# A change to a kernel

A Trainium2 kernel in raw Bass. Each change is traced through the code before it is run; then its result is given, and at the end why.

## The inputs

From the reference program:

~~~python
D_MODEL = 1024
BATCH = 1
SEQ = 256
DEPTH = 1
CHUNK = 64
Q_BLOCK = 128
MIX_WIDTH = D_MODEL
POOL_WIDTH = MIX_WIDTH // 2
POOL_WINDOWS = (2, 4, 8, 16)
POOL_GROUPS = len(POOL_WINDOWS)
POOL_GROUP_DIM = POOL_WIDTH // POOL_GROUPS
ATTN_WIDTH = MIX_WIDTH - POOL_WIDTH
DIFF_HEAD_DIM = 64
V_HEAD_DIM = 2 * DIFF_HEAD_DIM
N_DIFF_HEADS = ATTN_WIDTH // V_HEAD_DIM
IN_WIDTH = POOL_WIDTH + 3 * ATTN_WIDTH
D_FF = 2816
CONV_WIDTH = 3
ROPE_THETA = 10000.0
EPS = 1e-6
D_MIX = 2 * D_MODEL
SSD_WIDTH = D_MIX // 2
SSD_HEAD_DIM = 64
SSD_HEADS = SSD_WIDTH // SSD_HEAD_DIM
SSD_GROUPS = 2
SSD_STATE = 128
SSD_CONV = 4
SSD_XBC = SSD_WIDTH + 2 * SSD_GROUPS * SSD_STATE
ML_WIDTH = D_MIX - SSD_WIDTH
ML_HEADS = 8
ML_HEAD_DIM = ML_WIDTH // ML_HEADS
ML_CONV = 4
IN_COLS = (SSD_WIDTH + SSD_XBC + SSD_HEADS) + (4 * ML_WIDTH + 2 * ML_HEADS)
MOE_GROUPS = 4
EXPERTS_PER_GROUP = 8
N_EXPERTS = MOE_GROUPS * EXPERTS_PER_GROUP
TOP_K = 2
D_EXPERT = D_MODEL // 2
STAB_INIT = -1e30
def setup_inputs(seed=0):
    out = dict(first_inputs(seed))
    for name, value in second_inputs(seed + 1).items():
        if name != "x":
            out[name + "_2"] = value
    return out
def setup_inputs(seed=0):
    import zlib
    import numpy as np
    out = dict(_drawn_inputs(seed))
    spreads = {}
    factors = {'lambda_k2': 4.926,
     'conv_b': 2.695,
     'ml_conv_b_2': 3.43,
     'ml_i_bias_2': 64.0,
     'ml_norm_w_2': 12.517,
     'router_e_b_2': 24.151,
     'norm_f_w_2': 8.023,
     'lambda_q1': 3.803,
     'ssd_conv_b_2': 4.544,
     'ssd_norm_w_2': 4.34,
     'norm2_w_2': 3.085,
     'router_g_b_2': 5.183}
    for name, (base, spread) in spreads.items():
        noise = np.random.default_rng([zlib.crc32(name.encode()), seed]).standard_normal(out[name].shape)
        drawn = base * np.exp(spread * noise) if base else spread * noise
        out[name] = __import__('jax').numpy.asarray(drawn.astype(out[name].dtype))
    for name, factor in factors.items():
        out[name] = (out[name] * factor).astype(out[name].dtype)
    return out
~~~

## The kernel

This version passes the check below. Parts that the changes do not touch are left out, as marked.

~~~python
from contextlib import ExitStack
import numpy as np
import concourse.bass as bass
from concourse import mybir
P = 128
T = 2
S = 256
D = 1024
ALU = mybir.AluOpType
ACT = mybir.ActivationFunctionType
F32 = mybir.dt.float32
F32R = mybir.dt.float32r
I32 = mybir.dt.int32
AX = mybir.AxisListType.X
EPS = 1e-6
# ... lines 16 to 53 left out
def constants():
# ... lines 55 to 82 left out
    return c, pool.reshape(P, 1536)
KS = 0.25 * 128 ** -0.5
NSC = 64 ** -0.5
NG = FF // 2
LEAST = 4
# ... lines 88 to 97 stand in the diff
V_ROUTE = numbered(["h2l", "ge2", "mm", "units", "dm", "gates"])
A_ROUTE = numbered(["h2h", "ge2", "dm"])
# ... lines 100 to 109 stand in the diff
FT0 = numbered([("up", g) for g in range(NG)] + [("xbc", c) for c in range(6)]
               + [(n, c) for c in range(4) for n in ("mq", "mk")])
CVT = numbered([("xbc", c, f) for c in range(6) for f in range(2)]
# ... lines 113 to 162 left out
        self.sem, self.n = sem, 0
    def up(self):
        self.n += 1
        return self.sem
def bc(ap, *shape):
    return ap.broadcast_to(list(shape))
def build(nc, a, out):
    ctx = ExitStack()
    with ctx:
        def sb(name, *shape, dt=F32):
            return ctx.enter_context(nc.sbuf_tensor(name, [P, *shape], dt))
        def sem(name):
            return ctx.enter_context(nc.semaphore("s_" + name))
# ... lines 176 to 178 left out
        HTH, HTL = sb("HTH", 8, S, dt=F32R), sb("HTL", 8, S, dt=F32R)
        MXH, MXL = sb("MXH", 8, S, dt=F32R), sb("MXL", 8, S, dt=F32R)
        wsh, wsl = sb("wsh", 288, dt=F32R), sb("wsl", 288, dt=F32R)
        cn = sb("cn", NCN)
        pt = sb("pt", NPT)
        br = sb("br", NBR)
        X = sb("X", T, D)
        H = sb("H", T, D)
        TMP = sb("TMP", 2, 512)
# ... lines 188 to 190 left out
        bank = [ctx.enter_context(nc.psum_tensor(f"bank{i}", [P, 512], F32)) for i in range(8)]
# ... lines 192 to 200 left out
        ident, slt, ux = const("ident", 128), const("slt", 128), const("ux", 384)
        def ptcol(name, i=0, n=1):
            return pt[:, PT[name] + i:PT[name] + i + n]
# ... lines 204 to 214 left out
        mx, nm, sums, rr = small(4), small(4), small(4), small(4)
        os_, orr = small(8), small(8)
# ... lines 217 to 226 left out
        ZZ, XBCT, XS, VV = big(0, T, D), big(2048, 12, S), big(5120, T, D), big(7168, T, D)
        pool_a = BIG[:, 9216:10752]
        pool_w = BIG[:, 10752:11264].rearrange("p (g c) -> p g c", g=4)
        ang, kk, kc = (XBCT[:, 0, 64 * i:64 * i + 64].rearrange("p (t f) -> p t f", t=T) for i in range(3))
# ... lines 231 to 243 left out
        OG = XBCT[:, 0:8, :].rearrange("p (t a) b -> p t (a b)", t=T)
# ... lines 245 to 249 left out
        YM = XS
# ... lines 251 to 280 left out
        XCH, XCL = ([v[:, 4 * i:4 * i + 4, :].rearrange("p a (b c) -> p (a b) c", c=128) for i in range(2)]
                    for v in (MXH, MXL))
        HIH, HIL = ([HTH[:, o + i:o + i + 1, :].rearrange("p a (b c) -> p (a b) c", c=128)
                     for i in range(2)] for o in (0, 2))
        SG = [cvf[:, i * 512:(i + 1) * 512] for i in range(2)]
# ... lines 286 to 299 stand in the diff
            return (0 if kind == "mq" else 8) + 2 * c + f, QKT[:, 4 * (c % 2) + (2 if kind == "mk" else 0) + f, :]
        d_x = [sem(f"d_x{t}") for t in range(T)]
        d_cn, d_cn2, d_pt, d_pos, d_br, d_pa, d_pw, d_gb, d_wsm, d_iota, d_wrt, d_gbf, d_out = (
# ... lines 303 to 305 left out
        p_used, p_cols, p_tok0, p_rt, p_score, p_pmean, p_pmix, p_prob, p_av, p_ft0, p_sp, p_spT, p_cb, p_xsT = (
# ... lines 307 to 310 left out
        a_wh, a_sq, a_h1, a_colh, a_rot, a_vcp, a_pcp, a_rtc, a_lam, a_ex, a_atc, a_pmc, a_pmh, a_osq, a_upi, a_sil, \
            a_uph = (sem("a_" + n) for n in ("wh", "sq", "h1", "colh", "rot", "vcp", "pcp", "rtc", "lam", "ex", "atc",
                                             "pmc", "pmh", "osq", "upi", "sil", "uph"))
        a_cvi, a_cvs, a_cth, a_whs, a_sptv, a_ln, a_aexp, a_zs, a_xsc, a_sege, a_vv, a_og, a_gsq, a_emx, a_stc, a_ogt, \
            a_nexp, a_csq = (sem("a_" + n) for n in ("cvi", "cvs", "cth", "whs", "sptv", "ln", "aexp", "zs", "xsc",
# ... lines 316 to 324 stand in the diff
                                                  "gz", "gn", "dd", "nmx", "sv", "ymd", "cen", "gh", "xa"))
        v_route, v_sel, v_xst, v_gm, v_xc, v_gs, v_hid, v_hil, v_yg, v_yl, v_fo = (
            sem("v_" + n) for n in ("route", "sel", "xst", "gm", "xc", "gs", "hid", "hil", "yg", "yl", "fo"))
# ... lines 328 to 330 left out
        def sync(e):
            def load_piece(i, src):
                if i >= RAW:
                    if is_whole(i - RAW):
                        e.wait_ge(p_used, i - RAW + 1)
                    else:
                        e.wait_ge(v_wl, splits_before(i - RAW) + 1)
                dst = raw[i % RAW][:, :].rearrange("p (k n) -> p k n", k=src.shape[1])
                e.dma_start(dst, src).then_inc(d_raw[i % RAW], 16)
# ... lines 340 to 392 left out
            for t in range(T):
                e.wait_ge(v_fo, t + 1)
                e.dma_start(out[t * P:(t + 1) * P, :], X[:, t, :]).then_inc(d_out, 16)
            e.wait_ge(d_out, 16 * T)
        def scalar(e):
            own = Count(own_a)
            def split(i):
# ... lines 400 to 402 left out
                e.activation(WH[i % HL][:, :], raw[i % RAW][:, :], ACT.Copy).then_inc(a_wh, 1)
# ... lines 404 to 408 left out
                    e.activation(cvf, X[:, t, :], ACT.Square, accum_out=ss[:, t:t + 1]).then_inc(a_sq, 1)
# ... lines 410 to 423 stand in the diff
                else:
                    e.wait_ge(p_used, piece + 1)
            e.dma_start(br[:, :], a["br"].partition_broadcast(P)).then_inc(d_br, 16)
            e.dma_start(pool_a, a["pool_a"]).then_inc(d_pa, 16)
# ... lines 428 to 434 stand in the diff
                e.wait_ge(v_ang, i + 1)
# ... lines 436 to 438 left out
            for t in range(T):
                evac("v", t, PI["v", 1])
                e.activation(VV[:, t, 0:512], bank[4 + t][:, :], ACT.Copy).then_inc(a_vcp, 1)
            for t in range(T):
                for c in range(2):
                    e.wait_ge(p_rt, 2 * t + c + 1)
                    e.activation(RT8[:, 4 * c:4 * c + 4, t * 128:(t + 1) * 128],
                                 bank[6 + c][:, :].rearrange("p (k s) -> p k s", k=4), ACT.Copy).then_inc(a_rtc, 1)
            e.wait_ge(v_lam, 1)
            e.activation(lm[:, 2:4], lm[:, 0:2], ACT.Exp).then_inc(a_lam, 1)
            def soft(h):
                for n in range(2):
# ... lines 451 to 454 left out
                    for i, (c0, c1) in enumerate(HALF_C):
                        e.activation(sx[:, c0:c1], sx[:, c0:c1], ACT.Exp, bias=nm[:, 2 * n + i:2 * n + i + 1],
                                     scale=NSC, accum_out=sums[:, 2 * n + i:2 * n + i + 1]).then_inc(a_ex, 1)
# ... lines 458 to 476 left out
            for g in range(4):
                e.wait_ge(p_pmean, g + 1)
                e.activation(dT[:, g, :], bank[2 + g % 2][:, 0:256], ACT.Copy).then_inc(a_pmc, 1)
# ... lines 480 to 489 left out
            for t in range(T):
# ... lines 491 to 502 stand in the diff
                    split(PI["gate", g] + 2)
                    split(PI["val", g] + 2)
                    for f in range(2):
# ... lines 506 to 512 left out
                        for half in range(2):
                            c = 22 * half + j
                            e.activation(ub[:, half, :], bank[w][:, half * 256:half * 256 + 256], ACT.Identity,
                                         bias=ptcol("conv_b", c), scale=ptcol("conv_w", 88 + c)).then_inc(a_upi, 1)
# ... lines 517 to 521 left out
                        e.activation(MXH[:, 2 * (g % 2) + f, :], ub[:, 1, :], ACT.Copy).then_inc(a_uph, 1)
                if 0 < g < NG:
                    split(PI["down", g - 1] + 2)
# ... lines 525 to 531 stand in the diff
                             else ("ml_conv_w_2", "ml_conv_b_2", 16))
                for f in range(2):
# ... lines 534 to 546 left out
                    e.activation(u, bank[banks[f]][:, 0:256], ACT.Identity, bias=ptcol(cb, j),
                                 scale=ptcol(cw, 3 * n + j)).then_inc(a_cvi, 1)
# ... lines 549 to 588 left out
            for h in range(17):
                if h < 16:
# ... lines 591 to 593 left out
                    e.activation(EE[h % 3], bank[4 + h % 2][:, 0:384], ACT.Exp).then_inc(a_sege, 1)
                if h % 2 == 0 and h < 16:
                    n, kh = fill[h // 2]
                    split(PI[n, kh] + 2)
                    if kh:
                        c = int(n[1])
                        for t in range(T):
                            evac(n, t, PI[n, 1])
                            if n[0] == "v":
                                e.activation(VV[:, t, c * 512:(c + 1) * 512], bank[6 + t][:, :],
                                             ACT.Copy).then_inc(a_vv, 1)
                            else:
                                e.activation(OG[:, t, c * 512:(c + 1) * 512], bank[6 + t][:, :],
                                             ACT.Copy).then_inc(a_og, 1)
# ... lines 608 to 615 stand in the diff
                for t, (c0, c1) in enumerate(HALF_C):
                    e.activation(DD[h % 2][:, c0:c1], DD[h % 2][:, c0:c1], ACT.Exp,
                                 bias=nmx[:, t, h:h + 1]).then_inc(a_emx, 1)
            def ml_turned(h):
# ... lines 620 to 622 left out
                e.activation(ST[h % 2], bank[MLY[h]][:, 0:384], ACT.Copy).then_inc(a_stc, 1)
            def centre_squares(g):
                for t in range(T):
                    e.wait_ge(v_cen, 2 * g + t + 1)
                    e.activation(TMP[:, t, :].rearrange("p (h c) -> p h c", h=4), heads4(YM, t, g),
                                 ACT.Square).then_inc(a_csq, 1)
# ... lines 629 to 636 stand in the diff
                if h < 6:
# ... lines 638 to 651 left out
                if h == 3:
                    e.wait_ge(a_og, 4)
                    e.activation(OG, OG, ACT.Tanh, scale=0.5).then_inc(a_ogt, 1)
                elif h == 4:
                    e.activation(nmx[:, :, 0:4], nmx[:, :, 0:4], ACT.Exp).then_inc(a_nexp, 1)
# ... lines 657 to 671 stand in the diff
            e.wait_ge(a_h1, HROW["n2"])
            e.activation(H2H, H[:, :, :], ACT.Copy).then_inc(a_route, 1)
            e.wait_ge(p_sp, 2)
            e.activation(TMP[0:36, 1, 0:256], bank[4][0:36, 0:256], ACT.Copy).then_inc(a_sptv, 1)
# ... lines 676 to 687 left out
            for k in range(8):
                w = GATB[2 * k]
                e.wait_ge(p_gat, 2 * k + 1)
                e.activation(XST[k // 4][:, k % 4, 0:NS // 2], bank[w][:, 0:NS // 2], ACT.Copy,
                             scale=ptcol("norm2_w_2", k)).then_inc(a_xst, 1)
# ... lines 693 to 753 left out
            for j in range(NT):
                for hf in range(2):
                    i = 2 * j + hf
                    e.activation(WH[i // 4][:, (i % 4) * 512:(i % 4 + 1) * 512], YACC[hf][:, j, :],
                                 ACT.Copy).then_inc(a_yh, 1)
            squares("out", (v_xadd, v_xadd), (10, 12))
        def vector(e):
            own = Count(own_v)
            def split(i):
                e.wait_ge(a_wh, splits_before(i) + 1)
                r, h, l = raw[i % RAW][:, :], WH[i % HL], WL[i % HL]
                e.tensor_tensor(l[:, :], r, h[:, :].bitcast(F32), ALU.subtract).then_inc(v_wl, 1)
            def mean_eps(dst, src, n):
                return e.tensor_scalar(dst, src, 1.0 / n, EPS, ALU.mult, ALU.add)
            def row0(name):
                for t in range(T):
                    e.wait_ge(a_sq, SQ[name, t])
# ... lines 771 to 801 stand in the diff
                else:
                    e.wait_ge(p_used, piece + 1)
            def add_to_x(banks):
                for i, b in enumerate(banks):
# ... lines 806 to 813 stand in the diff
            e.tensor_copy(posf, sm[:, 0:2].bitcast(I32)).then_inc(own.up(), 1)
            e.wait_ge(d_cn, 16)
            e.wait_ge(own.sem, own.n)
            for t in range(T):
                e.tensor_scalar(ang[:, t, :], const("invf", 32), posf[:, t:t + 1], None,
# ... lines 819 to 822 left out
            for dst, kb, off_ in ((sin, kk, 0.0), (cos, kc, 0.25)):
                if not off_:
                    e.wait_ge(own.sem, own.n)
                e.tensor_scalar(kb, ang, 1.0 / 6.283185307179586, off_, ALU.mult, ALU.add).then_inc(own.up(), 1)
                e.wait_ge(own.sem, own.n)
                e.tensor_scalar(kb, kb, MAGIC, None, ALU.add).then_inc(own.up(), 1)
# ... lines 829 to 841 left out
            def rope(c, t):
                src = bank[4 + 2 * c + t][:, :].rearrange("p (g f) -> p g f", f=32)
# ... lines 844 to 849 left out
                else:
                    e.wait_ge(v_rope, k)
                e.tensor_tensor(A, src, cb, ALU.mult).then_inc(own.up(), 1)
                e.tensor_tensor(B, src, sbb, ALU.mult).then_inc(v_ropm, 1)
# ... lines 854 to 856 left out
                e.wait_ge(v_ropm, k + 1)
                e.tensor_tensor(o[:, :, 0, :], Av[:, :, 0, :], Bv[:, :, 1, :], ALU.subtract)
                e.tensor_tensor(o[:, :, 1, :], Bv[:, :, 0, :], Av[:, :, 1, :], ALU.add).then_inc(v_rope, 1)
            for c in range(2):
                split(2 * c + 2)
                split(2 * c + 3)
                for t in range(T):
                    rope(c, t)
            split(6)
# ... lines 866 to 872 stand in the diff
                e.tensor_tensor(lt, br[:, 128 * i:128 * i + 64], br[:, 128 * i + 64:128 * i + 128],
# ... lines 874 to 877 left out
                else:
                    e.reduce_sum(lm[:, 1:2], lt, AX).then_inc(v_lam, 1)
            e.wait_ge(a_lam, 1)
            e.tensor_tensor(lm[:, 4:5], lm[:, 3:4], lm[:, 2:3], ALU.subtract).then_inc(own.up(), 1)
            e.wait_ge(own.sem, own.n)
            e.tensor_scalar(lm[:, 5:6], lm[:, 4:5], -0.2, None, ALU.add).then_inc(own.up(), 1)
# ... lines 884 to 914 left out
            def pool_mix(g):
# ... lines 916 to 919 left out
                e.tensor_scalar(tv, bank[2 + g % 2][:, 0:256], ptcol("pool_scale", g), None,
                                ALU.mult).then_inc(v_pmv, 1)
                e.wait_ge(a_pmh, g + 1)
                e.tensor_tensor(MXL[:, g, :], tv, MXH[:, g, :].bitcast(F32), ALU.subtract).then_inc(v_pml, 1)
# ... lines 924 to 933 left out
            for t in range(T):
                o = bank[t][:, :].rearrange("p (h c) -> p h c", h=4)
                ov = orr[:, 4 * t:4 * t + 4]
# ... lines 937 to 959 stand in the diff
                    split(PI["gate", g] + 2)
                    split(PI["val", g] + 2)
                    for f in range(2):
# ... lines 963 to 979 left out
                        e.tensor_tensor(MXL[:, 2 * (g % 2) + f, :], ub[:, 1, :],
                                        MXH[:, 2 * (g % 2) + f, :].bitcast(F32), ALU.subtract).then_inc(v_mxl, 1)
# ... lines 982 to 985 left out
            for t in range(T):
                e.wait_ge(a_sq, SQ["fin", t])
                mean_eps(rs[:, t:t + 1], ss[:, t:t + 1], D).then_inc(v_ms, 1)
            e.wait_ge(d_gb, 16)
            for t in range(T):
                e.wait_ge(g_rstd, RSTD["fin", t])
# ... lines 992 to 998 stand in the diff
                for f in range(2):
# ... lines 1000 to 1002 left out
                    b = bank[banks[f]]
# ... lines 1004 to 1064 left out
            def group_norm(g):
                e.wait_ge(a_gsq, 2 * g + 2)
                mean_eps(grs[:, 2 * g:2 * g + 2], gss[:, 2 * g:2 * g + 2], 512).then_inc(v_ms, 1)
                e.wait_ge(g_rstd, RSTD[f"ssd{g}"])
                for t in range(T):
                    yv = XS[:, t, g * 512:(g + 1) * 512]
                    e.tensor_scalar(yv, yv, grs[:, 2 * g + t:2 * g + t + 1], None, ALU.mult).then_inc(v_gn, 1)
            fill = [(n, kh) for n in ("v0", "v1", "o0", "o1") for kh in range(2)]
            e.wait_ge(v_cbv, 2)
            for h in range(17):
                if h < 16:
                    e.wait_ge(a_sege, h + 1)
                    e.tensor_tensor(EE[h % 3], EE[h % 3], CB[:, h // 8, :], ALU.mult).then_inc(v_ww, 1)
                if h % 2 == 0 and h < 16:
                    split(PI[fill[h // 2]] + 2)
                if h == 9:
                    gated(0)
# ... lines 1082 to 1094 stand in the diff
                DDi = DD[h % 2]
                e.wait_ge(p_mld, h + 1)
                if h > 1:
                    e.wait_ge(p_mlT, h - 1)
                e.tensor_tensor(DDi, bank[4 + h % 2][:, 0:384], const("neg", 384), ALU.add).then_inc(v_dd, 1)
                e.wait_ge(v_dd, h + 1)
# ... lines 1101 to 1139 left out
            def centre(g, after):
# ... lines 1141 to 1146 left out
                for t in range(T):
# ... lines 1148 to 1152 left out
                    mean_eps(va[:, b, :], va[:, b, :], 128).then_inc(v_ms, 1)
            def gate_heads(g):
                for t in range(T):
                    yv, ov = heads4(YM, t, g), heads4(OG, t, g)
                    e.wait_ge(g_rstd, RSTD[f"ml{g}", t])
                    e.tensor_tensor(yv, yv, ov, ALU.mult).then_inc(own.up(), 1)
                for t in range(T):
                    yv = heads4(YM, t, g)
                    e.wait_ge(own.sem, own.n - 1 + t)
                    e.scalar_tensor_tensor(out=yv, in0=yv, scalar=0.5,
                                           in1=bc(va[:, 2 * t + g, :].unsqueeze(2), P, 4, 128), op0=ALU.mult,
                                           op1=ALU.mult).then_inc(v_gh, 1)
# ... lines 1165 to 1172 stand in the diff
                ml_sums(h)
# ... lines 1174 to 1189 left out
                if h == 3:
                    e.wait_ge(a_ogt, 1)
                    e.tensor_scalar(OG, OG, 1.0, None, ALU.add).then_inc(own.up(), 1)
                elif h == 4:
                    divide(0)
                    mu_done = own.n
                elif h == 5:
# ... lines 1197 to 1211 stand in the diff
            e.tensor_tensor(H2L, H[:, :, :], H2H.bitcast(F32), ALU.subtract).then_inc(v_route, 1)
            e.wait_ge(p_spT, 2)
            e.wait_ge(v_route, V_ROUTE["h2l"])
            for t in range(T):
                e.tensor_tensor(L[:, t, :], bank[5][:, t * 64:t * 64 + 36], brow("router_g_b_2", 36),
                                ALU.add).then_inc(own.up(), 1)
# ... lines 1218 to 1382 left out
            def unit(u):
# ... lines 1384 to 1387 left out
                for k in range(2):
                    xs4 = XST[k].rearrange("p k (t c) -> p k t c", t=NT)
                    dh, dl = XCH[u % 2][:, 4 * k:4 * k + 4, :], XCL[u % 2][:, 4 * k:4 * k + 4, :]
# ... lines 1391 to 1516 left out
        def tensor(e):
# ... lines 1518 to 1521 left out
            def warm(n, w):
                for _ in range(n):
                    e.matmul(bank[w][:, 0:128], ident, ident, start=True, stop=True)
            def piece(i, k):
                e.wait_ge(v_wl, splits_before(i) + 1)
                return [v[i % HL][:, :].rearrange("p (k n) -> p k n", k=k) for v in (WH, WL)]
            def transpose4(w, src):
# ... lines 1529 to 1543 stand in the diff
                    if free:
                        e.wait_ge(free[t][0], free[t][1])
                    for k in range(4):
                        ts = slice(t * 128, (t + 1) * 128)
                        p = three(bank[banks[t]][:, :], lh[:, 4 * kh + k, ts], ll[:, 4 * kh + k, ts], wh[:, k, :],
# ... lines 1549 to 1553 left out
            def feature_tiles(i, banks, c, free, half, between=None):
                wh, wl = piece(i, 8)
                for f in range(2):
                    if free:
                        e.wait_ge(free[f][0], free[f][1])
                    for k in range(8):
                        fs = slice(f * 128, (f + 1) * 128)
                        p = three(bank[banks[f]][:, c:c + 256], wh[:, k, fs], wl[:, k, fs], HTH[:, k, :],
                                  HTL[:, k, :], k == 0, k == 7)
                    if f:
                        p.then_inc(p_used, 1)
                    elif half:
                        p.then_inc(p_ft0, 1)
# ... lines 1567 to 1575 stand in the diff
            tok_half(HTH, HTL, PI["v", 0], 0, (4, 5), ((v_ropm, 1), (v_ropm, 2)))
            tok_half(HTH, HTL, PI["v", 1], 1, (4, 5), tok0=True)
            for t in range(T):
                for c in range(2):
                    e.wait_ge(v_rope, 2 * c + t + 1)
                    if t:
                        e.wait_ge(a_rtc, c + 1)
                    else:
                        e.wait_ge(v_ropm, 3 + c)
# ... lines 1585 to 1645 left out
            av(3)
# ... lines 1647 to 1662 stand in the diff
                    feature_tiles(PI["gate", g], ws, 0,
                                  ((v_upt, 2 * g - 3), (v_upt, 2 * g - 2)) if g > 1 else (), False)
                    feature_tiles(PI["val", g], ws, 256, (), True)
                if g:
                    wh, wl = piece(PI["down", g - 1], 2)
                    for f in range(2):
                        j, s = 2 * (g - 1) + f, 2 * ((g - 1) % 2) + f
                        e.wait_ge(v_mxl, j + 1)
                        for t in range(T):
                            for hf in range(2):
                                ts, hs = slice(t * 128, (t + 1) * 128), slice(hf * 512, (hf + 1) * 512)
                                p = three(bank[2 * t + hf][:, :], MXH[:, s, ts], MXL[:, s, ts], wh[:, f, hs],
# ... lines 1675 to 1683 stand in the diff
                              ((v_cvt, k - 4), (v_cvt, k - 3)) if c > 1 else (), True)
# ... lines 1685 to 1709 left out
            for t in range(T):
                for b in range(2):
# ... lines 1712 to 1715 left out
                    for k in range(4):
                        m = e.transpose(bank[4 + b][:, k * 128:(k + 1) * 128],
                                        XBCT[:, 4 * b + k, t * 128:(t + 1) * 128], ident)
                    m.then_inc(p_xsT, 1)
            tok_half(HTH, HTL, PI["z1", 0], 0, (6, 7), ((a_zs, 1), (a_zs, 2)))
            tok_half(HTH, HTL, PI["z1", 1], 1, (6, 7), tok0=True)
            def ssd_seg(h):
# ... lines 1723 to 1732 stand in the diff
                e.matmul(b[:, 0:256], la[:, 0:128], ux[:, 0:256], start=True, stop=False)
                e.matmul(b[:, 128:256], la[:, 256:384], ux[:, 0:128], start=False, stop=True)
                e.matmul(b[:, 256:384], la[:, 128:256], ux[:, 0:128], start=True, stop=True).then_inc(p_seg, 1)
            def ssd_y(h):
                hb, hc, ee = h // 8, (h % 8) * 64, EE[h % 3]
                xd0, xd1 = XDT[:, 0, h * 64:(h + 1) * 64], XDT[:, 1, h * 64:(h + 1) * 64]
                e.wait_ge(v_ww, h + 1)
# ... lines 1740 to 1745 left out
            for h in range(17):
                if h < 16:
                    ssd_seg(h)
                if h % 2 == 0 and h < 16:
                    n, kh = fill[h // 2]
                    tok_half(HTH, HTL, PI[n, kh], kh, (6, 7), () if kh else fill_free[n], tok0=kh)
# ... lines 1752 to 1767 stand in the diff
                e.matmul(b[:, 0:128], ux[:, 0:128], R[:, 0:128], start=True, stop=True)
# ... lines 1769 to 1771 left out
            def ml_s(h):
# ... lines 1773 to 1779 stand in the diff
                    e.wait_ge(a_stc, h)
# ... lines 1781 to 1783 left out
            def ml_y(h):
                if h < 7:
                    e.wait_ge(v_dd, h + 2)
# ... lines 1787 to 1800 left out
            def conv(kind, c, free, between=None):
                feature_tiles(PI[kind, c], (6, 7), 0, free, True, between)
            def cvt_free(kind, c):
                k = CVT[kind, c, 0]
                return (v_cvt, k - 2), (v_cvt, k - 1)
# ... lines 1806 to 1818 stand in the diff
                ml_s(h)
                if h < 6:
                    kind, c = "mk" if h % 2 else "mq", h // 2 + 1
                    free = ((v_xa, 1), (v_xa, 2)) if h == 5 else cvt_free(kind, c)
                    conv(kind, c, free, lambda h=h: ml_y(h))
                    ml_v(h)
                if h == 4:
                    e.wait_ge(v_coll, COL["ssd1", 1])
# ... lines 1827 to 1829 left out
                if h == 6:
                    k = CVT["mk", 3, 0]
                    tok_half(MXH, MXL, PI["wm1", 0], 0, (6, 7), ((v_cvt, k), (v_cvt, k + 1)))
                if h == 7:
                    tok_half(MXH, MXL, PI["wm1", 1], 1, (6, 7), tok0=True)
                if h > 5:
# ... lines 1836 to 1856 stand in the diff
            bw = bank[6]
# ... lines 1858 to 1902 left out
            def down(u, i):
                wh, wl = piece(i, 2)
# ... lines 1905 to 1921 left out
            def unit(u):
# ... lines 1923 to 1926 left out
                for b in range(2):
# ... lines 1928 to 1931 left out
                    for kh in range(2):
                        wh, wl = piece(i, 4)
# ... lines 1934 to 1969 left out
        block = ctx.enter_context(nc.Block())
# ... lines 1971 to 2004 left out
~~~

## The check

Each version is built for the chip and then run in the instruction-level simulator with its race detector on. The run must end, and the outputs must be finite and agree with the reference within bounds. A version can fail by a data race, a semaphore race, a deadlock, NaN or inf, wrong values, a read of memory that it has not written, or a refusal by the build. The simulator fills memory that was never written with NaN and refuses most reads of bytes that still belong to an earlier tile. The race detector takes semaphore waits and drains, with what follows from them, as order. Queue order serves between TensorE's matmuls and transposes, except in the row-tile case below; on another engine it does not order a compute instruction's write after an earlier compute instruction's read, whatever the distance. It also counts as data races, when nothing orders them, two engines on one PSUM bank and 32-partition quadrant, reads included; two matmuls from different row tiles of one tiling mode into one bank and quadrant; and two Pool instructions in which different Q7 cores both read or both write the same 16 partitions, the cores being counted from each operand's start partition. A wait on an engine's compute instruction covers its earlier compute instructions. Most reads of SBUF or PSUM bytes last written under another tensor's name are refused, padding included.

## Change 1, to the kernel above

~~~diff
--- before.py
+++ after.py
@@ -88,10 +88,8 @@
 HALF_C = ((0, 128), (128, 384))
 def numbered(names):
     return {n: i + 1 for i, n in enumerate(names)}
-COL = numbered([(s, t, b) for s in ("mix",) for t in range(T) for b in range(2)] + [("attn", t) for t in range(T)]
-               + [(s, t, b) for s in ("ffn", "n1") for t in range(T) for b in range(2)]
-               + [(s, t) for s in ("ssd0", "ssd1", "ml0", "ml1") for t in range(T)]
-               + [("n2", t, b) for t in range(T) for b in range(2)])
+COL = numbered([(s, j) for s in ("mix", "attn", "ffn", "n1", "ssd0", "ssd1", "ml0", "ml1", "n2")
+                for j in range(4 if s in ("mix", "ffn", "n1", "n2") else 2)])
 RSTD = numbered([(s, t) for s in ("mix", "attn", "ffn", "fin", "n1") for t in range(T)] + ["ssd0", "ssd1"]
                 + [(s, t) for s in ("ml0", "ml1", "n2", "out") for t in range(T)])
 SQ = numbered([(s, t) for s in ("mix", "ffn", "fin", "n1", "n2", "out") for t in range(T)])
@@ -100,10 +98,6 @@
 P_ROUTE = numbered(["counts", "gates"])
 HROW = numbered(["mix", "ffn", "n1", "n2"])
 TOK0 = numbered(["q", "k", "v", "p", "z0", "z1", "v0", "v1", "o0", "o1", "wm0", "wm1", "we0", "we1"])
-COLJ = {n: (n[2] if len(n) == 3 else n[1]) for n in COL}
-COLJ.update({("ssd0", 0): 0, ("ssd0", 1): 0})
-COLJ.update({(s, t): 1 - t for s in ("ssd1", "ml0", "ml1") for t in range(T)})
-COLJ.update({("n2", t, b): 1 - b for t in range(T) for b in range(2)})
 MLS = [4, 5, 4, 5, 4, 5, 4, 4]
 MLY = [5, 4, 5, 4, 5, 4, 5, 5]
 GATB = [7, 0, 1, 2, 3, 4, 5, 6] * 2
@@ -286,14 +280,10 @@
         GU = [(0, 1), (2, 3)]
         TBK, YB = 4, (6, 7)
         tri, ones = ux[:, 0:128], ux[:, 128:256]
-        def cols4(v):
-            return v.rearrange("p (k c) -> p k c", k=4)
         def heads4(v, t, g):
             return v[:, t, g * 512:(g + 1) * 512].rearrange("p (h c) -> p h c", h=4)
         def sx_of(h, n):
             return Sx[:, ((h % 2) * 2 + n) * 384:((h % 2) * 2 + n + 1) * 384]
-        def col_dst(name, dh, dl, t, b):
-            return [d[:, 4 * b:4 * b + 4, t * 128:(t + 1) * 128] for d in (dh, dl)]
         def conv_tile(kind, c, f):
             if kind == "xbc":
                 return 2 * c + f, XBCT[:, 2 * c + f, :]
@@ -316,9 +306,9 @@
                                                      "sege", "vv", "og", "gsq", "emx", "stc", "ogt", "nexp", "csq"))
         a_route, a_xst, a_selT, a_xch, a_sg, a_hih, a_tmpc, a_yh = (
             sem("a_" + n) for n in ("route", "xst", "selT", "xch", "sg", "hih", "tmpc", "yh"))
-        v_wl, v_ms, v_h0, v_colv, v_coll, v_ang, v_ropm, v_rope, v_lam, v_nm, v_rec, v_sm, v_pmv, v_pml, v_ors, v_on, \
+        v_wl, v_ms, v_h0, v_coll, v_ang, v_ropm, v_rope, v_lam, v_nm, v_rec, v_sm, v_pmv, v_pml, v_ors, v_on, \
             v_xadd, v_upg, v_upt, v_upm, v_mxl, v_fx = (
-                sem("v_" + n) for n in ("wl", "ms", "h0", "colv", "coll", "ang", "ropm", "rope", "lam", "nm", "rec",
+                sem("v_" + n) for n in ("wl", "ms", "h0", "coll", "ang", "ropm", "rope", "lam", "nm", "rec",
                                         "sm", "pmv", "pml", "ors", "on", "xadd", "upg", "upt", "upm", "mxl", "fx"))
         v_cvt, v_qk, v_wsl, v_gv, v_lem, v_lf, v_adt, v_cbv, v_xd, v_ww, v_gz, v_gn, v_dd, v_nmx, v_sv, v_ymd, v_cen, \
             v_gh, v_xa = (sem("v_" + n) for n in ("cvt", "qk", "wsl", "gv", "lem", "lf", "adt", "cbv", "xd", "ww",
@@ -410,14 +400,13 @@
             def row1(name):
                 e.wait_ge(g_rstd, RSTD[name, 1])
                 e.activation(H[:, 1, :], X[:, 1, :], ACT.Copy, scale=rs[:, 1:2]).then_inc(a_h1, 1)
-            def col_hi(block, dh):
-                j = COLJ[block]
-                e.wait_ge(v_colv, COL[block])
-                e.activation(dh, cols4(TMP[:, j, :]), ACT.Copy).then_inc(a_colh, 1)
-            def columns(name, dh):
-                for t in range(T):
-                    for b in range(2):
-                        col_hi((name, t, b), dh[:, 4 * b:4 * b + 4, t * 128:(t + 1) * 128])
+            def columns(name, gname, k0, banks, dh):
+                for j, w in enumerate(banks):
+                    e.wait_ge(p_cols, COL[name, j])
+                    for i in range(2):
+                        k = k0 + 2 * j + i
+                        e.activation(dh[:, 2 * j + i, :], bank[w][:, i * 256:(i + 1) * 256], ACT.Copy,
+                                     scale=ptcol(gname, k)).then_inc(a_colh, 1)
             def evac(name, t, piece):
                 if t == 0:
                     e.wait_ge(p_tok0, TOK0[name])
@@ -428,7 +417,8 @@
             e.dma_start(pool_w, a["pool_w"].rearrange("g c d -> c g d")).then_inc(d_pw, 16)
             squares("mix", d_x, (16, 16))
             row1("mix")
-            columns("mix", HTH)
+            e.wait_ge(d_pt, 16)
+            columns("mix", "norm_mix_g", 0, (4, 5, 6, 7), HTH)
             split(0)
             split(1)
             for i, dst in enumerate((sin, cos)):
@@ -491,12 +481,11 @@
                 if t:
                     e.wait_ge(v_ors, t)
                 e.activation(sqv, bank[t][:, :], ACT.Square).then_inc(a_osq, 1)
-            for t in range(T):
-                col_hi(("attn", t), MXH[:, 4:8, t * 128:(t + 1) * 128])
+            columns("attn", "attn_norm_g", 0, (2, 3), MXH[:, 4:8, :])
             split(12)
             squares("ffn", (v_xadd, v_xadd), (2, 4))
             row1("ffn")
-            columns("ffn", HTH)
+            columns("ffn", "norm_ffn_g", 0, (6, 7, 4, 5), HTH)
             split(13)
             for g in range(NG + 1):
                 if g < NG:
@@ -525,7 +514,7 @@
             squares("fin", (v_xadd, v_xadd), (6, 8))
             squares("n1", (v_fx, v_fx), (1, 2))
             row1("n1")
-            columns("n1", HTH)
+            columns("n1", "norm1_w_2", 0, (4, 5, 6, 7), HTH)
             split(PI["xbc", 0] + 1)
             def conv(kind, c, banks):
                 cw, cb, n = (("ssd_conv_w_2", "ssd_conv_b_2", 12) if kind == "xbc"
@@ -608,8 +597,7 @@
                 if h == 9:
                     gated_squares(0)
                 elif h == 13:
-                    for t in range(T):
-                        col_hi(("ssd0", t), MXH[:, 0:4, t * 128:(t + 1) * 128])
+                    columns("ssd0", "ssd_norm_w_2", 0, (4, 5), MXH[:, 0:4, :])
             gated_squares(1)
             def ml_exp(h):
                 e.wait_ge(v_nmx, h + 1)
@@ -629,8 +617,7 @@
             conv("mq", 0, (6, 7))
             conv("mk", 0, (6, 7))
             ml_exp(0)
-            for t in range(T):
-                col_hi(("ssd1", t), MXH[:, 4:8, t * 128:(t + 1) * 128])
+            columns("ssd1", "ssd_norm_w_2", 4, (5, 4), MXH[:, 4:8, :])
             for h in range(8):
                 if h < 7:
                     ml_exp(h + 1)
@@ -657,15 +644,13 @@
                 elif h == 5:
                     centre_squares(0)
                 elif h == 6:
-                    for t in range(T):
-                        col_hi(("ml0", t), HTH[:, 0:4, t * 128:(t + 1) * 128])
+                    columns("ml0", "ml_norm_w_2", 0, (0, 2), HTH[:, 0:4, :])
             split(PI["we", 0, 0] + 2)
             split(PI["we", 1, 0] + 2)
-            for t in range(T):
-                col_hi(("ml1", t), HTH[:, 4:8, t * 128:(t + 1) * 128])
+            columns("ml1", "ml_norm_w_2", 4, (0, 2), HTH[:, 4:8, :])
             squares("n2", (v_xa, v_xa), (7, 8))
             row1("n2")
-            columns("n2", HTH)
+            columns("n2", "norm2_w_2", 0, (4, 5, 6, 7), HTH)
             e.wait_ge(d_wrt, 16)
             e.activation(wsh[:, 0:288], wr_raw, ACT.Copy).then_inc(a_whs, 1)
             e.wait_ge(v_h0, HROW["n2"])
@@ -771,31 +756,15 @@
                     mean_eps(rs[:, t:t + 1], ss[:, t:t + 1], D).then_inc(v_ms, 1)
                 e.wait_ge(g_rstd, RSTD[name, 0])
                 e.tensor_scalar(H[:, 0, :], X[:, 0, :], rs[:, 0:1], None, ALU.mult).then_inc(v_h0, 1)
-            def col_scale(block, w, gname, b):
-                j = COLJ[block]
-                e.wait_ge(p_cols, COL[block])
-                e.tensor_tensor(cols4(TMP[:, j, :]), cols4(bank[w][:, :]),
-                                bc(ptcol(gname, 4 * b, 4).unsqueeze(2), P, 4, 128), ALU.mult).then_inc(v_colv, 1)
-            def col_lo(block, dh, dl):
-                j = COLJ[block]
-                e.wait_ge(a_colh, COL[block])
-                e.tensor_tensor(dl, cols4(TMP[:, j, :]), dh.bitcast(F32), ALU.subtract).then_inc(v_coll, 1)
-            def columns(name, gname, w0):
-                blocks = [(name, t, b) for t in range(T) for b in range(2)]
-                for i, (_, t, b) in enumerate(blocks):
-                    if COL[blocks[i]] > 2:
-                        e.wait_ge(v_coll, COL[blocks[i]] - 2)
-                    col_scale(blocks[i], 4 + (w0 + i) % 4, gname, b)
-                    if i:
-                        _, t, b = blocks[i - 1]
-                        col_lo(blocks[i - 1], *col_dst(name, HTH, HTL, t, b))
-                col_lo(blocks[3], *col_dst(name, HTH, HTL, 1, 1))
-            def half_columns(name, banks, gname, b, dh, dl):
-                for t in range(T):
-                    e.wait_ge(v_coll, COL[name, t] - 2)
-                    col_scale((name, t), banks[t], gname, b)
-                for t in range(T):
-                    col_lo((name, t), *col_dst(name, dh, dl, t, b))
+            def columns(name, gname, k0, banks, dh, dl):
+                for j, w in enumerate(banks):
+                    e.wait_ge(a_colh, 2 * COL[name, j])
+                    for i in range(2):
+                        m = e.scalar_tensor_tensor(out=dl[:, 2 * j + i, :], in0=bank[w][:, i * 256:(i + 1) * 256],
+                                                   scalar=ptcol(gname, k0 + 2 * j + i),
+                                                   in1=dh[:, 2 * j + i, :].bitcast(F32), op0=ALU.mult,
+                                                   op1=ALU.subtract)
+                    m.then_inc(v_coll, 1)
             def evac(name, t, piece):
                 if t == 0:
                     e.wait_ge(p_tok0, TOK0[name])
@@ -806,8 +775,7 @@
                     xv = X[:, i // 2, (i % 2) * 512:(i % 2 + 1) * 512]
                     e.tensor_tensor(xv, bank[b][:, :], xv, ALU.add).then_inc(v_xadd, 1)
             row0("mix")
-            e.wait_ge(d_pt, 16)
-            columns("mix", "norm_mix_g", 0)
+            columns("mix", "norm_mix_g", 0, (4, 5, 6, 7), HTH, HTL)
             split(0)
             split(1)
             e.wait_ge(d_pos, 16)
@@ -866,7 +834,6 @@
             split(7)
             lt = TMP[:, 0, 0:64]
             e.wait_ge(d_br, 16)
-            e.wait_ge(v_coll, COL["mix", 1, 1])
             for i in range(2):
                 if i:
                     e.wait_ge(own.sem, own.n)
@@ -937,23 +904,16 @@
                 e.wait_ge(a_osq, t + 1)
                 e.reduce_sum(os_[:, 4 * t:4 * t + 4], sqv.rearrange("p (h c) -> p h c", h=4), AX).then_inc(v_ors, 1)
                 e.wait_ge(v_ors, t + 1)
-                mean_eps(ov, os_[:, 4 * t:4 * t + 4], 128).then_inc(v_ms, 1)
+                e.tensor_scalar(ov, os_[:, 4 * t:4 * t + 4], 1.0 / (128 * 0.64), EPS / 0.64, ALU.mult, ALU.add).then_inc(v_ms, 1)
                 e.wait_ge(g_rstd, RSTD["attn", t])
-                e.tensor_scalar(ov, ov, 0.8, None, ALU.mult).then_inc(own.up(), 1)
-                e.wait_ge(own.sem, own.n)
                 e.tensor_tensor(H[:, t, 0:512].rearrange("p (h c) -> p h c", h=4), o,
                                 bc(ov.unsqueeze(2), P, 4, 128), ALU.mult).then_inc(v_on, 1)
-            for t in range(T):
-                e.wait_ge(v_pml, 3 + t)
-                col_scale(("attn", t), 2 + t, "attn_norm_g", 0)
-            for t in range(T):
-                ts = slice(t * 128, (t + 1) * 128)
-                col_lo(("attn", t), MXH[:, 4:8, ts], MXL[:, 4:8, ts])
+            columns("attn", "attn_norm_g", 0, (2, 3), MXH[:, 4:8, :], MXL[:, 4:8, :])
             split(12)
             e.wait_ge(p_used, PI["wo", 1, 1] + 1)
             add_to_x((4, 6, 5, 7))
             row0("ffn")
-            columns("ffn", "norm_ffn_g", 2)
+            columns("ffn", "norm_ffn_g", 0, (6, 7, 4, 5), HTH, HTL)
             split(13)
             for g in range(NG + 1):
                 if g < NG:
@@ -992,7 +952,7 @@
                 e.scalar_tensor_tensor(out=X[:, t, :], in0=X[:, t, :], scalar=rs[:, t:t + 1], in1=gb, op0=ALU.mult,
                                        op1=ALU.mult).then_inc(v_fx, 1)
             row0("n1")
-            columns("n1", "norm1_w_2", 0)
+            columns("n1", "norm1_w_2", 0, (4, 5, 6, 7), HTH, HTL)
             split(PI["xbc", 0] + 1)
             def conv(kind, c, banks):
                 cw, n = ("ssd_conv_w_2", 12) if kind == "xbc" else ("ml_conv_w_2", 16)
@@ -1082,13 +1042,7 @@
                 elif h == 11:
                     group_norm(0)
                 elif h == 13:
-                    d0 = [col_dst("ssd0", MXH, MXL, t, 0) for t in range(T)]
-                    e.wait_ge(v_ww, 9)
-                    col_scale(("ssd0", 0), 4, "ssd_norm_w_2", 0)
-                    col_lo(("ssd0", 0), *d0[0])
-                    e.wait_ge(v_coll, COL["ssd0", 0])
-                    col_scale(("ssd0", 1), 5, "ssd_norm_w_2", 0)
-                    col_lo(("ssd0", 1), *d0[1])
+                    columns("ssd0", "ssd_norm_w_2", 0, (4, 5), MXH[:, 0:4, :], MXL[:, 0:4, :])
             gated(1)
             group_norm(1)
             def ml_max(h):
@@ -1165,8 +1119,7 @@
             conv("mq", 0, (6, 7))
             conv("mk", 0, (6, 7))
             ml_max(0)
-            e.wait_ge(v_ww, 16)
-            half_columns("ssd1", (5, 4), "ssd_norm_w_2", 1, MXH, MXL)
+            columns("ssd1", "ssd_norm_w_2", 4, (5, 4), MXH[:, 4:8, :], MXL[:, 4:8, :])
             for h in range(8):
                 if h < 7:
                     ml_max(h + 1)
@@ -1197,15 +1150,15 @@
                     centre(0, mu_done)
                 elif h == 6:
                     gate_heads(0)
-                    half_columns("ml0", (0, 2), "ml_norm_w_2", 0, HTH, HTL)
+                    columns("ml0", "ml_norm_w_2", 0, (0, 2), HTH[:, 0:4, :], HTL[:, 0:4, :])
             split(PI["we", 0, 0] + 2)
             split(PI["we", 1, 0] + 2)
-            half_columns("ml1", (0, 2), "ml_norm_w_2", 1, HTH, HTL)
+            columns("ml1", "ml_norm_w_2", 4, (0, 2), HTH[:, 4:8, :], HTL[:, 4:8, :])
             for c in range(2):
                 for t in range(T):
                     x_add(f"we{c}", t, 6 - 2 * c + t, c, PI["we", c, 1])
             row0("n2")
-            columns("n2", "norm2_w_2", 0)
+            columns("n2", "norm2_w_2", 0, (4, 5, 6, 7), HTH, HTL)
             e.wait_ge(a_whs, 2)
             e.tensor_tensor(wsl[:, 0:288], wr_raw, wsh[:, 0:288].bitcast(F32), ALU.subtract).then_inc(v_wsl, 1)
             e.wait_ge(a_route, A_ROUTE["h2h"])
@@ -1529,15 +1482,19 @@
                 for k in range(4):
                     m = e.transpose(bank[w][:, k * 128:(k + 1) * 128], src[:, k * 128:(k + 1) * 128], ident)
                 return m
-            def columns(name, w0):
-                for t in range(T):
-                    if t:
-                        e.wait_ge(a_h1, HROW[name])
-                    else:
-                        e.wait_ge(v_h0, HROW[name])
-                    for b in range(2):
-                        w = 4 + (w0 + 2 * t + b) % 4
-                        transpose4(w, H[:, t, b * 512:(b + 1) * 512]).then_inc(p_cols, 1)
+            def columns(src, banks, ready, free=()):
+                for t in range(T):
+                    e.wait_ge(ready[t][0], ready[t][1])
+                    for j, w in enumerate(banks):
+                        if t == 0 and free:
+                            e.wait_ge(free[j][0], free[j][1])
+                        for i in range(2):
+                            m = e.transpose(bank[w][:, i * 256 + t * 128:i * 256 + (t + 1) * 128],
+                                            src[:, t, (2 * j + i) * 128:(2 * j + i + 1) * 128], ident)
+                        if t:
+                            m.then_inc(p_cols, 1)
+            def norm_columns(name, banks):
+                columns(H, banks, ((v_h0, HROW[name]), (a_h1, HROW[name])))
             def tok_half(lh, ll, i, kh, banks, free=(), tok0=False):
                 wh, wl = piece(i, 4)
                 for t in range(T):
@@ -1567,9 +1524,9 @@
                     if f == 0 and between:
                         between()
             e.wait_ge(d_cn, 16)
-            columns("mix", 0)
+            norm_columns("mix", (4, 5, 6, 7))
             warm(30, 0)
-            e.wait_ge(v_coll, COL["mix", 1, 1])
+            e.wait_ge(v_coll, COL["mix", 3])
             for c, n in enumerate("qk"):
                 for kh in range(2):
                     tok_half(HTH, HTL, PI[n, kh], kh, (4 + 2 * c, 5 + 2 * c), tok0=kh)
@@ -1647,16 +1604,14 @@
             e.wait_ge(v_pml, 4)
             for c in range(2):
                 tok_half(MXH, MXL, PI["wo", c, 0], 0, (4 + 2 * c, 5 + 2 * c))
-            for t in range(T):
-                e.wait_ge(v_on, t + 1)
-                transpose4(2 + t, H[:, t, 0:512]).then_inc(p_cols, 1)
+            columns(H, (2, 3), ((v_on, 1), (v_on, 2)))
             e.wait_ge(v_coll, COL["attn", 1])
             for c in range(2):
                 tok_half(MXH, MXL, PI["wo", c, 1], 1, (4 + 2 * c, 5 + 2 * c))
             warm(18, 0)
-            columns("ffn", 2)
+            norm_columns("ffn", (6, 7, 4, 5))
             warm(14, 0)
-            e.wait_ge(v_coll, COL["ffn", 1, 1])
+            e.wait_ge(v_coll, COL["ffn", 3])
             for g in range(NG + 1):
                 if g < NG:
                     ws = (4, 5) if g % 2 else (6, 7)
@@ -1675,9 +1630,9 @@
                                           wl[:, f, hs], j == 0, j == FF - 1)
                     p.then_inc(p_used, 1)
             warm(36, 7)
-            columns("n1", 0)
+            norm_columns("n1", (4, 5, 6, 7))
             warm(14, 0)
-            e.wait_ge(v_coll, COL["n1", 1, 1])
+            e.wait_ge(v_coll, COL["n1", 3])
             for c in range(6):
                 k = CVT["xbc", c, 0]
                 feature_tiles(PI["xbc", c], (6, 7) if c % 2 else (4, 5), 0,
@@ -1723,10 +1678,8 @@
                 la, b = LA[h % 2], bank[4 + h % 2]
                 if h < 2:
                     e.wait_ge(a_xsc, 3 + h)
-                elif h == 14:
-                    e.wait_ge(v_colv, COL["ssd0", 0])
-                elif h == 15:
-                    e.wait_ge(v_colv, COL["ssd0", 1])
+                elif h > 13:
+                    e.wait_ge(v_coll, COL["ssd0", h - 14])
                 else:
                     e.wait_ge(a_sege, h - 1)
                 e.wait_ge(g_la, h + 1)
@@ -1752,16 +1705,13 @@
                 if h:
                     ssd_y(h - 1)
                 if h == 13:
-                    for t in range(T):
-                        e.wait_ge(a_sege, 13 + t)
-                        e.wait_ge(v_gn, t + 1)
-                        transpose4(4 + t, XS[:, t, 0:512]).then_inc(p_cols, 1)
+                    columns(XS[:, :, 0:512], (4, 5), ((v_gn, 1), (v_gn, 2)), ((a_sege, 13), (a_sege, 14)))
             def ml_d(h):
                 R, b = RR[h % 2], bank[4 + h % 2]
                 if h == 0:
                     e.wait_ge(a_sege, 15)
                 elif h == 1:
-                    e.wait_ge(v_colv, COL["ssd1", 0])
+                    e.wait_ge(v_coll, COL["ssd1", 0])
                 else:
                     e.wait_ge(v_sv, h - 1)
                 e.wait_ge(g_mr, h + 1)
@@ -1773,7 +1723,7 @@
                 b, s = bank[MLS[h]], 4 * ((h // 2) % 2) + h % 2
                 q, k = QKT[:, s, :], QKT[:, s + 2, :]
                 if h == 0:
-                    e.wait_ge(v_colv, COL["ssd1", 1])
+                    e.wait_ge(v_coll, COL["ssd1", 1])
                 elif h == 7:
                     e.wait_ge(v_sv, 7)
                 else:
@@ -1806,13 +1756,7 @@
             conv("mq", 0, ((a_og, 3), (a_og, 4)))
             conv("mk", 0, cvt_free("mk", 0))
             ml_d(0)
-            for t in range(T):
-                e.wait_ge(v_gn, 3 + t)
-                if t:
-                    e.wait_ge(v_dd, 1)
-                else:
-                    e.wait_ge(a_sege, 16)
-                transpose4(5 - t, XS[:, t, 512:1024]).then_inc(p_cols, 1)
+            columns(XS[:, :, 512:1024], (5, 4), ((v_gn, 3), (v_gn, 4)), ((a_sege, 16), (v_dd, 1)))
             for h in range(8):
                 if h < 7:
                     ml_d(h + 1)
@@ -1836,21 +1780,17 @@
                     ml_y(h)
                     ml_v(h)
                 if h == 6:
-                    for t in range(T):
-                        e.wait_ge(v_gh, 1 + t)
-                        transpose4(2 * t, YM[:, t, 0:512]).then_inc(p_cols, 1)
+                    columns(YM[:, :, 0:512], (0, 2), ((v_gh, 1), (v_gh, 2)))
             e.wait_ge(v_coll, COL["ml0", 1])
             tok_half(HTH, HTL, PI["we", 0, 0], 0, (6, 7), ((v_xa, 3), (v_xa, 4)))
             tok_half(HTH, HTL, PI["we", 1, 0], 0, (4, 5), ((v_sv, 8), (a_stc, 8)))
-            for t in range(T):
-                e.wait_ge(v_gh, 3 + t)
-                transpose4(2 * t, YM[:, t, 512:1024]).then_inc(p_cols, 1)
+            columns(YM[:, :, 512:1024], (0, 2), ((v_gh, 3), (v_gh, 4)), ((v_coll, COL["ml0", 0]), (v_coll, COL["ml0", 1])))
             e.wait_ge(v_coll, COL["ml1", 1])
             for c in range(2):
                 tok_half(HTH, HTL, PI["we", c, 1], 1, (6 - 2 * c, 7 - 2 * c), tok0=True)
-            columns("n2", 0)
+            norm_columns("n2", (4, 5, 6, 7))
             warm(14, 0)
-            e.wait_ge(v_coll, COL["n2", 1, 1])
+            e.wait_ge(v_coll, COL["n2", 3])
             small_proj(36, 2)
             small_turn(36, 2)
             e.wait_ge(v_route, V_ROUTE["mm"])
~~~

### Trace

**1. Hunks in order.**
- `COL` becomes (name, j), one number per bank; `COLJ`, `cols4`, `col_dst` and semaphore `v_colv` go.
- ACT `columns` now reads PSUM with a scale and writes `dh`, two `a_colh` increments per bank. ACT gains `d_pt`.
- ACT call sites: mix, attn, ffn, n1, ssd0, ssd1, ml0, ml1, n2.
- Vector `columns`: a `scalar_tensor_tensor` from the bank into `dl`, one `v_coll` per bank; TMP is no longer used here. Waits on `d_pt`, `v_pml`, `v_ww` and `v_coll - 2` go, and the `lt` wait goes.
- Attention norm folds 0.8 into mean and eps.
- TensorE `columns`: bank layout is two feature tiles × 256 tokens; `p_cols` once per bank at t=1.
- TensorE waits in `ssd_seg`, `ml_d`, `ml_s` move to `v_coll`.

**2. Numbers.** `COL`: mix 1–4, attn 5–6, ffn 7–10, n1 11–14, ssd0 15–16, ssd1 17–18, ml0 19–20, ml1 21–22, n2 23–26. TensorE, ACT and Vector call in that order. `p_cols` rises only `if t:`, so by 1 per bank. `a_colh` reaches 2·COL after both tiles, and Vector waits `2 * COL[name, j]`: 2 for mix 0, 30 for ssd0 0, 52 for n2 3. `m.then_inc(v_coll, 1)` follows the second tile and covers the first. Each semaphore has one incrementing engine, so no other increment can meet a wait.

**3. Layout.** Tile 2j+i of token half t goes to `i * 256 + t * 128`. For j=3, i=1, t=1 that is columns 384–511 from source columns 896–1023. ACT reads `i * 256:(i + 1) * 256` into `dh[:, 7, :]`, 256 tokens. For ssd1, `k0`=4 gives weights 4–7, and the sliced `MXH[:, 4:8, :]` takes index 0–3. Values match the old layout, and `bank*g - dh` is the old low part.

**4. Operand legality.** The Trainium skill's PSUM page allows a VectorE instruction at most one tensor input from PSUM; here only in0 is, with in1 and the [P,1] scalar in SBUF, all from partition 0. ACT Copy with a pointer scale already stands in `row1`. Each read stays in one bank.

**5. Do two engines meet on one bank?** TensorE finishes bank j before `p_cols`, then works on j+1. ACT reads bank j, and Vector reads it only after both ACT copies. ACT may be on j+1 while Vector is on j, a different bank. At t=0 all banks are filled partly, but no reader starts until t=1 of that bank. The transposes overwrite separate columns, so nothing accumulates.

**6. Are the norm banks free at t=0?**
- mix: banks 4–7 have no printed earlier use.
- ffn: 6,7,4,5 were read by `add_to_x((4, 6, 5, 7))`, ahead of `row0("ffn")`, and TensorE waits `v_h0`, which covers earlier Vector work.
- n1 and n2 use the same argument through `row0`; the last `x_add` reads of 4–7 precede `v_h0` for n2.

Afterwards TensorE waits `v_coll` for j=3 before reusing the banks; the `warm` calls there use bank 0.

**7. attn.** Bank 3 is now written after `v_on` 1 instead of 2. Could pool mixing still read it? TensorE has already passed `e.wait_ge(v_pml, 4)`, which follows Vector's reads of banks 2 and 3 and, through TensorE's later use, ACT's copies. H rows wait `v_on` 1 and 2 separately.

**8. ssd0 at h=13.** t=0: `v_gn` 1, then `a_sege` 13 for bank 4 (head 12) and `a_sege` 14 for bank 5 (head 13). ACT issues both before its h=13 `columns`. `ssd_seg(14)` waits `COL["ssd0", 0]`=15, freeing bank 4; `ssd_seg(15)` waits 16 for bank 5. Is there a cycle? Vector's h=13 work needs only `a_sege` 14 and then `a_colh`; TensorE's `ssd_y(12)` needs `v_ww` 13, raised earlier. None.

**9. ssd1.** `ml_d(0)` fills bank 4 first. `columns` takes bank 5 after `a_sege` 16, then bank 4 after `v_dd` 1. Vector raises `v_dd` 1 in `ml_max(0)`, ahead of its `columns`; ACT's `ml_exp(0)` needs `v_nmx` from that same call. `ml_d(1)` (bank 5) waits 17, `ml_s(0)` (bank 4) waits 18: the right j for each.

**10. ml0, ml1.** Bank 2 in ml0 is now written after `v_gh` 1, where it used to follow `v_gh` 2. Both increments belong to the final loop of `gate_heads(0)`, and a wait on `v_gh` 1 covers every earlier Vector instruction, `divide(0)` and `centre(0)` included. The value-product lines that fill banks 0–3 are left out. For ml1 the `free` list waits 19 and 20, the last reads of banks 0 and 2.

**11. Overwriting HTH, HTL, MXH, MXL.** ACT formerly waited on Vector's `v_colv`; now on `p_cols`. The old readers are TensorE matmuls issued before those transposes, and Vector's subtracts that read the high parts, which TensorE had already waited for (`v_coll`, `v_pml`, `v_mxl`), so the `p_cols` wait covers them. In ml1, tiles 4–7 are written while `we` kh=0 matmuls read tiles 0–3, and those are also earlier on TensorE. `dl` follows through `a_colh`.

**12. Removed Vector waits.** `v_coll - 2` guarded TMP slots. `v_pml 3 + t`, `v_ww` 9 and `v_ww` 16 preceded TMP writes and `MXL` writes; the latter now follow `p_cols`, hence `v_gn` 2 or 4, issued after those `ww` counts. The `lt` write no longer meets a column read of TMP. `centre_squares` writes TMP after `v_cen`, which covers earlier Vector readers. The aliases of TMP are left out.

**13. `d_pt`.** Vector reads `pt` with no wait of its own. ACT waits 16 before any `a_colh`, and Vector waits `a_colh`, so the order follows. The DMA issue line is left out; it formerly had to land before Vector's first column work, so it cannot depend on it.

**14. Attention norm.** os/(128·0.64)+EPS/0.64 is (mean+EPS)/0.64; its inverse root is 0.8/√(mean+EPS), the old product. One `v_ms` per t remains, so `g_rstd` numbering holds. The removed `own` wait guarded only the removed scaling; `ov` is read after `g_rstd`.

**15. Weighing.** No fault found. The riskiest new access is Vector rereading each bank directly with TensorE soon reusing banks 4 and 5; `e.wait_ge(v_coll, COL["ssd0", h - 14])` and its ssd1 counterparts close it. The remaining doubt is a left-out line using a removed name. The forecast is a pass.

Verdict before the run: it passes the check (chance of passing: 88 in 100).

### Result

The version passed the check.

## Why change 1 passed

A near version failed with a data race:

~~~text
RaceCondition: Single-core race (core 0)
READ(pt) without proper synchronization with prior op WRITE(pt) that updates s_d_pt to 16, but this READ only waited on s_d_pt >= 0. The prior op is SDMA packets on HWDGE queue of SP (qSPDynamicHW) engines 0,1,2,3,4,5,6,7,8,9,10,11,12,13,14,15 (#3 on engine 0).
Prior Instruction I-55 :  SP DMACopy out=[dt.float32@pt_set:[[372, 128], [1, 372]]] in=[dt.float32@in_pt_set:[[372, 128], [1, 372]]] queue=qSPDynamicHW mode=Copy oob_is_err=True cce_op=AluOpType.bypass single_packet=False ant_dge_precooked=True  update:S[s_d_pt]+=16
[cut]
~~~

From that version to this one:

~~~diff
--- before.py
+++ after.py
@@ -418,4 +418,5 @@
             squares("mix", d_x, (16, 16))
             row1("mix")
+            e.wait_ge(d_pt, 16)
             columns("mix", "norm_mix_g", 0, (4, 5, 6, 7), HTH)
             split(0)
~~~

The weights in `pt` arrive by DMA, and this change gives them a new first reader. Before, Vector applied the scale, and its `e.wait_ge(d_pt, 16)` stood before `columns("mix", ...)`. ACT then only copied the finished TMP after `v_colv`. Now ACT itself reads `scale=ptcol(gname, k)`, Vector reads `scalar=ptcol(...)` after it, and Vector's wait is removed.

What keeps this right is the single ACT line `e.wait_ge(d_pt, 16)` between `row1("mix")` and `columns("mix", "norm_mix_g", 0, ...)`. It covers ACT directly. Vector is covered by what follows: its `e.wait_ge(a_colh, 2 * COL[name, j])` starts at 2, and ACT raises `a_colh` only after that wait.

The near version differs by that line alone. Its message says a READ of `pt` "only waited on s_d_pt >= 0" against the SP DMA that raises `s_d_pt` to 16. The reader is cut off; likely it is ACT's first scaled copy, whose `p_cols` wait orders it after TensorE but not after the DMA.

The deciding rule is the stated check, that semaphore waits and what follows from them count as order. The skill's DMA page agrees that data has landed only once the full 16 has arrived. On a chip, the near version could scale by stale weights (not run).

The trace in hindsight. Step 13 decided it: it found that Vector has no `d_pt` wait of its own and closed that through ACT's wait and `a_colh`, which is the line the near version lacks. Step 15 named bank reuse as the riskiest access instead.

Step 11 has a false phrase: for ml1, tiles 4–7 "are written while" the `we` kh=0 matmuls read tiles 0–3. ACT writes after `p_cols`, whose transposes follow those matmuls on TensorE, as the step's next clause implies.

The other recounted numbers hold: `COL` ends at 26, and `a_colh` waits are 2, 30 and 52.

Steps 7, 10, 12 and 13 lean partly on left-out lines. The pass settles, for the simulator, the TMP aliases and the doubt about a removed name.

To carry over. When a change moves the first read of a DMA-loaded table to another engine and deletes the old engine's wait, check that every reader, the new first one included, either waits for the DMA's full count itself or has a wait that follows from such a wait.
